# Expert-weight prefetch ahead of the capacity-overflow branch in the MoE loop

A Trainium2 kernel in Tile, reviewed for correctness before it was run.

## The reference

~~~python
import math
import jax, jax.numpy as jnp
from jax import lax
import numpy as np
D_MODEL = 1024
BATCH = 1
SEQ = 256
DEPTH = 1
ATTN_HEADS = 8
HEAD_DIM = 64
ATTN_WIDTH = ATTN_HEADS * HEAD_DIM
Q_BLOCK = 128
POOL_WINDOWS = (2, 4, 8, 16)
POOL_GROUPS = len(POOL_WINDOWS)
POOL_WIDTH = D_MODEL - ATTN_WIDTH
POOL_GROUP_DIM = POOL_WIDTH // POOL_GROUPS
IN_WIDTH = 3 * ATTN_WIDTH + ATTN_HEADS + POOL_WIDTH
N_EXPERT_GROUPS = 4
EXPERTS_PER_GROUP = 8
TOP_K_EXPERT = 2
D_EXPERT = 256
N_MOD = 6
EPS = 1e-6
NEG_INF = -1e30
FGATE_BIAS_INIT = 3.0
def rmsnorm(x, g):
    xf = x.astype(jnp.float32)
    y = xf * lax.rsqrt(jnp.mean(xf * xf, axis=-1, keepdims=True) + EPS)
    return (y * g.astype(jnp.float32)).astype(x.dtype)
def modulate(h, shift, scale):
    return h * (1.0 + scale[:, None, :]) + shift[:, None, :]
def forgetting_attention(q, k, v, log_f):
    B, S, H, dh = q.shape
    nb = S // Q_BLOCK
    qh = q.transpose(0, 2, 1, 3)
    kh = k.transpose(0, 2, 1, 3)
    vh = v.transpose(0, 2, 1, 3)
    F = jnp.cumsum(log_f, axis=1).transpose(0, 2, 1)
    q_blocks = qh.reshape(B, H, nb, Q_BLOCK, dh).transpose(2, 0, 1, 3, 4)
    fq_blocks = F.reshape(B, H, nb, Q_BLOCK).transpose(2, 0, 1, 3)
    starts = jnp.arange(nb, dtype=jnp.int32) * Q_BLOCK
    key_pos = jnp.arange(S, dtype=jnp.int32)
    scale = 1.0 / math.sqrt(dh)
    def one_block(args):
        qb, fqb, start = args
        s = jnp.einsum('bhqd,bhkd->bhqk', qb, kh).astype(jnp.float32) * scale
        s = s + fqb[..., None] - F[:, :, None, :]
        qpos = start + jnp.arange(Q_BLOCK, dtype=jnp.int32)
        causal = key_pos[None, :] <= qpos[:, None]
        s = jnp.where(causal[None, None], s, NEG_INF)
        p = jax.nn.softmax(s, axis=-1).astype(vh.dtype)
        return jnp.einsum('bhqk,bhkd->bhqd', p, vh)
    out = lax.map(one_block, (q_blocks, fq_blocks, starts))
    return out.transpose(1, 0, 3, 2, 4).reshape(B, S, H * dh)
def trailing_mean(cs, w):
    S = cs.shape[1]
    prev = jnp.pad(cs[:, :S - w], ((0, 0), (w, 0), (0, 0)))
    cnt = jnp.minimum(jnp.arange(1, S + 1), w).astype(jnp.float32)
    return (cs - prev) / cnt[None, :, None]
def multiscale_pool(u, w_pool, pool_scale):
    B, S, _ = u.shape
    ug = u.reshape(B, S, POOL_GROUPS, POOL_GROUP_DIM)
    cs = jnp.cumsum(ug.astype(jnp.float32), axis=1)
    pooled = jnp.stack(
        [trailing_mean(cs[:, :, g, :], w) for g, w in enumerate(POOL_WINDOWS)], axis=2)
    diff = (pooled - ug.astype(jnp.float32)).astype(u.dtype)
    mixed = jnp.einsum('bsgc,gcd->bsgd', diff, w_pool)
    return mixed.reshape(B, S, POOL_WIDTH) * pool_scale
def hierarchical_moe(h, w_rg, b_rg, w_re, b_re, w_gate, w_up, w_down):
    lg = jnp.matmul(h, w_rg).astype(jnp.float32) + b_rg
    pg = jax.nn.softmax(lg, axis=-1)
    top_p, top_g = lax.top_k(pg, 1)
    le = jnp.einsum('td,gde->tge', h, w_re).astype(jnp.float32) + b_re
    le_sel = jnp.take_along_axis(le, top_g[:, :, None], axis=1)[:, 0]
    ev, ei = lax.top_k(le_sel, TOP_K_EXPERT)
    ew = jax.nn.softmax(ev, axis=-1)
    e_comb = jnp.sum(jax.nn.one_hot(ei, EXPERTS_PER_GROUP, dtype=jnp.float32) * ew[..., None], axis=1)
    g_comb = jax.nn.one_hot(top_g[:, 0], N_EXPERT_GROUPS, dtype=jnp.float32) * top_p
    comb = (g_comb[:, :, None] * e_comb[:, None, :]).astype(h.dtype)
    y = jnp.zeros_like(h)
    for g in range(N_EXPERT_GROUPS):
        a = jnp.einsum('td,edf->tef', h, w_gate[g])
        b = jnp.einsum('td,edf->tef', h, w_up[g])
        act = jax.nn.silu(a) * b * comb[:, g, :, None]
        y = y + jnp.einsum('tef,efd->td', act, w_down[g])
    return y
def first_inputs(seed: int = 0) -> dict:
    key = jax.random.key(seed)
    ks = jax.random.split(key, 20)
    f32 = jnp.float32
    D, L = D_MODEL, DEPTH
    G, E, F = N_EXPERT_GROUPS, EXPERTS_PER_GROUP, D_EXPERT
    def nrm(k, shape, scale):
        return jax.random.normal(k, shape, f32) * scale
    return {
        "x": nrm(ks[0], (BATCH, SEQ, D), 1.0),
        "c": nrm(ks[1], (BATCH, D), 1.0),
        "norm_mix_g": 1.0 + nrm(ks[2], (L, D), 0.02),
        "norm_ffn_g": 1.0 + nrm(ks[3], (L, D), 0.02),
        "norm_final_g": 1.0 + nrm(ks[4], (D,), 0.02),
        "w_ada": nrm(ks[5], (L, D, N_MOD * D), 0.5 * D ** -0.5),
        "b_ada": nrm(ks[6], (L, N_MOD * D), 0.02),
        "w_in": nrm(ks[7], (L, D, IN_WIDTH), D ** -0.5),
        "b_fgate": FGATE_BIAS_INIT + nrm(ks[8], (L, ATTN_HEADS), 0.1),
        "w_pool": nrm(ks[9], (L, POOL_GROUPS, POOL_GROUP_DIM, POOL_GROUP_DIM), POOL_GROUP_DIM ** -0.5),
        "pool_scale": 1.0 + nrm(ks[10], (L, POOL_WIDTH), 0.1),
        "w_out": nrm(ks[11], (L, D, D), D ** -0.5),
        "w_router_group": nrm(ks[12], (L, D, G), D ** -0.5),
        "b_router_group": nrm(ks[13], (L, G), 0.01),
        "w_router_expert": nrm(ks[14], (L, G, D, E), D ** -0.5),
        "b_router_expert": nrm(ks[15], (L, G, E), 0.01),
        "w_expert_gate": nrm(ks[16], (L, G, E, D, F), D ** -0.5),
        "w_expert_up": nrm(ks[17], (L, G, E, D, F), D ** -0.5),
        "w_expert_down": nrm(ks[18], (L, G, E, F, D), F ** -0.5),
    }
def first_block(x, c, norm_mix_g, norm_ffn_g, norm_final_g, w_ada, b_ada, w_in, b_fgate,
              w_pool, pool_scale, w_out, w_router_group, b_router_group, w_router_expert,
              b_router_expert, w_expert_gate, w_expert_up, w_expert_down):
    B, S, D = x.shape
    split_pts = [ATTN_WIDTH, 2 * ATTN_WIDTH, 3 * ATTN_WIDTH, 3 * ATTN_WIDTH + ATTN_HEADS]
    c_act = jax.nn.silu(c)
    for l in range(DEPTH):
        mod = jnp.matmul(c_act, w_ada[l]) + b_ada[l]
        sh_m, sc_m, gt_m, sh_f, sc_f, gt_f = jnp.split(mod, N_MOD, axis=-1)
        h = modulate(rmsnorm(x, norm_mix_g[l]), sh_m, sc_m)
        proj = jnp.matmul(h, w_in[l])
        q, k, v, f_logit, u = jnp.split(proj, split_pts, axis=-1)
        q = q.reshape(B, S, ATTN_HEADS, HEAD_DIM)
        k = k.reshape(B, S, ATTN_HEADS, HEAD_DIM)
        v = v.reshape(B, S, ATTN_HEADS, HEAD_DIM)
        log_f = jax.nn.log_sigmoid(f_logit.astype(jnp.float32) + b_fgate[l].astype(jnp.float32))
        attn_out = forgetting_attention(q, k, v, log_f)
        pool_out = multiscale_pool(u, w_pool[l], pool_scale[l])
        mix = jnp.matmul(jnp.concatenate([attn_out, pool_out.astype(attn_out.dtype)], axis=-1), w_out[l])
        x = x + gt_m[:, None, :] * mix
        h = modulate(rmsnorm(x, norm_ffn_g[l]), sh_f, sc_f)
        ffn = hierarchical_moe(h.reshape(B * S, D), w_router_group[l], b_router_group[l],
                               w_router_expert[l], b_router_expert[l], w_expert_gate[l],
                               w_expert_up[l], w_expert_down[l])
        x = x + gt_f[:, None, :] * ffn.reshape(B, S, D)
    return rmsnorm(x, norm_final_g)
CHUNK = 64
SB_HEADS = 8
SB_HEAD_DIM = 64
SB_WIDTH = SB_HEADS * SB_HEAD_DIM
HG_HEADS = 4
HG_HEAD_DIM = 128
HG_WIDTH = HG_HEADS * HG_HEAD_DIM
N_BRANCH = 2
D_FF = 4 * D_MODEL
IN_COLS = 3 * SB_WIDTH + 4 * HG_WIDTH + N_BRANCH * D_MODEL
def rmsnorm_2(x, g):
    xf = x.astype(jnp.float32)
    y = xf * lax.rsqrt(jnp.mean(xf * xf, axis=-1, keepdims=True) + EPS)
    return y * g.astype(jnp.float32)
def split_heads(t, n_heads):
    b, s, w = t.shape
    return t.reshape(b, s, n_heads, w // n_heads).transpose(0, 2, 1, 3)
def merge_heads(t):
    b, h, s, d = t.shape
    return t.transpose(0, 2, 1, 3).reshape(b, s, h * d)
def stick_breaking_attention(q, k, v):
    b, h, s, dh = q.shape
    nb = s // Q_BLOCK
    scale = dh ** -0.5
    qb = q.reshape(b, h, nb, Q_BLOCK, dh).transpose(2, 0, 1, 3, 4)
    kpos = jnp.arange(s)
    def block(args):
        qi, i = args
        qpos = i * Q_BLOCK + jnp.arange(Q_BLOCK)
        z = jnp.einsum('bhqd,bhkd->bhqk', qi, k) * scale
        mask = kpos[None, :] < qpos[:, None]
        log_beta = jax.nn.log_sigmoid(z)
        log_rem = jnp.where(mask, log_beta - z, 0.0)
        between = lax.cumsum(log_rem, axis=3, reverse=True) - log_rem
        w = jnp.where(mask, jnp.exp(log_beta + between), 0.0)
        return jnp.einsum('bhqk,bhkd->bhqd', w, v)
    out = lax.map(block, (qb, jnp.arange(nb)))
    return out.transpose(1, 2, 0, 3, 4).reshape(b, h, s, dh)
def hgrn2_chunkwise(q, k, v, log_f):
    b, h, s, dk = q.shape
    dv = v.shape[-1]
    nc = s // CHUNK
    def to_chunks(t):
        return t.reshape(b, h, nc, CHUNK, t.shape[-1]).transpose(2, 0, 1, 3, 4)
    qc, kc, vc, gc = to_chunks(q), to_chunks(k), to_chunks(v), to_chunks(log_f)
    causal = jnp.arange(CHUNK)[:, None] >= jnp.arange(CHUNK)[None, :]
    def step(state, inp):
        qi, ki, vi, gi = inp
        bcum = jnp.cumsum(gi, axis=2)
        diff = bcum[:, :, :, None, :] - bcum[:, :, None, :, :]
        decay = jnp.exp(jnp.where(causal[:, :, None], diff, -jnp.inf))
        scores = jnp.einsum('bhtd,bhsd,bhtsd->bhts', qi, ki, decay)
        o = jnp.einsum('bhts,bhse->bhte', scores, vi) \
            + jnp.einsum('bhtd,bhde->bhte', qi * jnp.exp(bcum), state)
        b_last = bcum[:, :, -1:, :]
        k_dec = ki * jnp.exp(b_last - bcum)
        state = jnp.exp(b_last[:, :, 0, :])[..., None] * state \
            + jnp.einsum('bhsd,bhse->bhde', k_dec, vi)
        return state, o
    s0 = jnp.zeros((b, h, dk, dv), jnp.float32)
    _, o = lax.scan(step, s0, (qc, kc, vc, gc))
    return o.transpose(1, 2, 0, 3, 4).reshape(b, h, s, dv)
def hybrid_layer(x, layer, norm1_g, w_in, b_gate, lb_logits, hg_norm_g, w_o_sb, w_o_hg, w_out,
                 norm2_g, w_ff1, w_ff2):
    f32 = jnp.float32
    xn = rmsnorm_2(x, norm1_g[layer])
    u = xn @ w_in[layer].astype(f32)
    c = np.cumsum([SB_WIDTH, SB_WIDTH, SB_WIDTH, HG_WIDTH, HG_WIDTH, HG_WIDTH, HG_WIDTH, D_MODEL])
    q_sb, k_sb, v_sb, f_raw, i_hg, q_hg, g_hg, gate_sb, gate_hg = jnp.split(u, list(c), axis=-1)
    o_sb = stick_breaking_attention(split_heads(q_sb, SB_HEADS), split_heads(k_sb, SB_HEADS),
                                    split_heads(v_sb, SB_HEADS))
    o_sb = merge_heads(o_sb)
    lb_all = jnp.cumsum(jax.nn.softmax(lb_logits.astype(f32), axis=0), axis=0)
    lb = lb_all[layer]
    sig = jax.nn.sigmoid(f_raw)
    f = lb + (1.0 - lb) * sig
    log_f = jnp.log(f)
    k_hg = (1.0 - lb) * jax.nn.sigmoid(-f_raw)
    o_hg = hgrn2_chunkwise(split_heads(jax.nn.silu(q_hg), HG_HEADS), split_heads(k_hg, HG_HEADS),
                           split_heads(i_hg, HG_HEADS), split_heads(log_f, HG_HEADS))
    o_hg = rmsnorm_2(o_hg, hg_norm_g[layer].reshape(HG_HEADS, 1, HG_HEAD_DIM))
    o_hg = merge_heads(o_hg) * jax.nn.silu(g_hg)
    bg = b_gate[layer].astype(f32)
    g_a = jax.nn.sigmoid(gate_sb + bg[:D_MODEL])
    g_b = jax.nn.sigmoid(gate_hg + bg[D_MODEL:])
    merged = g_a * (o_sb @ w_o_sb[layer].astype(f32)) + g_b * (o_hg @ w_o_hg[layer].astype(f32))
    h = x.astype(f32) + merged @ w_out[layer].astype(f32)
    hn = rmsnorm_2(h, norm2_g[layer])
    a = jnp.square(jax.nn.relu(hn @ w_ff1[layer].astype(f32)))
    h = h + a @ w_ff2[layer].astype(f32)
    return h
def second_inputs(seed: int = 0) -> dict:
    key = jax.random.key(seed)
    ks = jax.random.split(key, 14)
    f32 = jnp.float32
    def nrm(k, shape, fan_in):
        return jax.random.normal(k, shape, f32) * (fan_in ** -0.5)
    return {
        "x": jax.random.normal(ks[0], (BATCH, SEQ, D_MODEL), f32),
        "norm1_g": 1.0 + 0.05 * jax.random.normal(ks[1], (DEPTH, D_MODEL), f32),
        "w_in": nrm(ks[2], (DEPTH, D_MODEL, IN_COLS), D_MODEL),
        "b_gate": 0.05 * jax.random.normal(ks[3], (DEPTH, N_BRANCH * D_MODEL), f32),
        "lb_logits": 0.5 * jax.random.normal(ks[4], (DEPTH + 1, HG_WIDTH), f32),
        "hg_norm_g": 1.0 + 0.05 * jax.random.normal(ks[5], (DEPTH, HG_WIDTH), f32),
        "w_o_sb": nrm(ks[6], (DEPTH, SB_WIDTH, D_MODEL), SB_WIDTH),
        "w_o_hg": nrm(ks[7], (DEPTH, HG_WIDTH, D_MODEL), HG_WIDTH),
        "w_out": nrm(ks[8], (DEPTH, D_MODEL, D_MODEL), D_MODEL),
        "norm2_g": 1.0 + 0.05 * jax.random.normal(ks[9], (DEPTH, D_MODEL), f32),
        "w_ff1": nrm(ks[10], (DEPTH, D_MODEL, D_FF), D_MODEL),
        "w_ff2": nrm(ks[11], (DEPTH, D_FF, D_MODEL), D_FF),
        "final_g": 1.0 + 0.05 * jax.random.normal(ks[12], (D_MODEL,), f32),
    }
def second_block(x, norm1_g, w_in, b_gate, lb_logits, hg_norm_g, w_o_sb, w_o_hg, w_out,
              norm2_g, w_ff1, w_ff2, final_g):
    h = x.astype(jnp.float32)
    for layer in range(DEPTH):
        h = hybrid_layer(h, layer, norm1_g, w_in, b_gate, lb_logits, hg_norm_g, w_o_sb, w_o_hg,
                         w_out, norm2_g, w_ff1, w_ff2)
    return rmsnorm_2(h, final_g).astype(x.dtype)
def setup_inputs(seed=0):
    out = dict(first_inputs(seed))
    for name, value in second_inputs(seed + 1).items():
        if name != "x":
            out[name + "_2"] = value
    return out
def reference(
    x, c, norm_mix_g, norm_ffn_g, norm_final_g, w_ada, b_ada, w_in, b_fgate, w_pool, pool_scale,
    w_out, w_router_group, b_router_group, w_router_expert, b_router_expert, w_expert_gate,
    w_expert_up, w_expert_down, norm1_g_2, w_in_2, b_gate_2, lb_logits_2, hg_norm_g_2, w_o_sb_2,
    w_o_hg_2, w_out_2, norm2_g_2, w_ff1_2, w_ff2_2, final_g_2,
):
    x = first_block(
        x, c, norm_mix_g, norm_ffn_g, norm_final_g, w_ada, b_ada, w_in, b_fgate, w_pool,
        pool_scale, w_out, w_router_group, b_router_group, w_router_expert, b_router_expert,
        w_expert_gate, w_expert_up, w_expert_down,
    )
    return second_block(
        x, norm1_g_2, w_in_2, b_gate_2, lb_logits_2, hg_norm_g_2, w_o_sb_2, w_o_hg_2, w_out_2,
        norm2_g_2, w_ff1_2, w_ff2_2, final_g_2,
    )
_drawn_inputs = setup_inputs
def setup_inputs(seed=0):
    import zlib
    import numpy as np
    out = dict(_drawn_inputs(seed))
    spreads = {}
    factors = {'norm_mix_g': 6.121,
     'norm_ffn_g': 4.22,
     'b_fgate': 47.405,
     'b_router_group': 8.0,
     'b_router_expert': 8.0,
     'b_gate_2': 6.14,
     'lb_logits_2': 3.237,
     'hg_norm_g_2': 3.585}
    for name, (base, spread) in spreads.items():
        noise = np.random.default_rng([zlib.crc32(name.encode()), seed]).standard_normal(out[name].shape)
        drawn = base * np.exp(spread * noise) if base else spread * noise
        out[name] = __import__('jax').numpy.asarray(drawn.astype(out[name].dtype))
    for name, factor in factors.items():
        out[name] = (out[name] * factor).astype(out[name].dtype)
    return out
~~~

## The kernel before

This version deadlocked:

~~~text
DeadlockException: Deadlock detected!
Tile w10_2001 (needed by I-2002, InstDMACopy from kernel.py::39) is waiting for a slot of tag 'w10' (without tag= or offset=, a tile's tag is its name) of pool 'ring2' (bufs=1); all of that tag's slots are held by w10_1975.
If the tiles on a line above must be live at the same time, raise bufs= for their tag or give some of them another tag.
  line 1510, in kernel: with tile.TileContext(nc) as tc:
~~~

Parts that the change does not touch are left out, as marked.

~~~python
from contextlib import ExitStack
from itertools import chain
import numpy as np
import concourse.bass as bass
import concourse.tile as tile
from concourse import mybir
from concourse.bass import ds
F32 = mybir.dt.float32
F32R = mybir.dt.float32r
BF = mybir.dt.bfloat16
I32 = mybir.dt.int32
AF = mybir.ActivationFunctionType
OP = mybir.AluOpType
AX = mybir.AxisListType
PSUM = bass.MemoryType.PSUM
EPS = 1e-6
C_IO, C_TG, C_TE, C_SEL, C_PRC, C_N = 0, 32, 36, 44, 52, 116
V_C, V_GM, V_GF, V_G1, V_G2, V_BG, V_PS, V_HG, V_LB, V_BF, V_BR, V_BA, V_N = 0, 8, 16, 24, 32, 40, 56, 60, 64, 72, 73, 109, 157
def nb(tag):
    return {"f3": 3, "t5": 5}.get(tag, 4)
class Stream:
    def __init__(self, nc, look):
# ... lines 23 to 33 left out
    def load_to(self, n):
        while self.n_load < min(n, len(self.srcs)):
            src, slot = self.srcs[self.n_load]
            pool, tag = self.slots[slot]
            t = pool.tile([128, 2048], F32, name=f"w{slot}", tag=tag)
# ... lines 39 to 41 left out
    def next(self):
        i = self.whole.pop(0)
        self.load_to(i + 1)
        return self.raw.pop(i)
    def split_to(self, n):
        nc = self.nc
        while len(self.parts) + self.held < n and self.halves:
            i, h = self.halves.pop(0)
            self.load_to(i + 1)
            w = self.raw[i][:, 1024 * h:1024 * h + 1024]
            if h:
                del self.raw[i]
            hi = self.split_pool.tile([128, 1024], F32R, name="whi")
            lo = self.split_pool.tile([128, 1024], F32R, name="wlo")
# ... lines 56 to 66 left out
    def unsplit(self):
        i = self.halves.pop(0)[0]
        self.halves.pop(0)
        self.load_to(i + 1)
        return self.raw.pop(i)
    def next2(self, ahead=True):
# ... lines 73 to 92 left out
SOME = (1, 1, 1, 1, 1, 3, 2, 2)
ND = 256
def body(tc, nc, ctx, a, out):
    ring = ctx.enter_context(tc.tile_pool(name="ring", bufs=1))
    hp_ = ctx.enter_context(tc.tile_pool(name="hp", bufs=1))
    cp = ctx.enter_context(tc.tile_pool(name="cp", bufs=1))
    def pad(pool, n):
        pool.tile([128, n // 4], F32, name="pad", bufs=1)
    pad(hp_, 288)
    V, S, G = nc.vector, nc.scalar, nc.gpsimd
# ... lines 103 to 112 left out
    xt = cp.tile([128, 2, 1024], F32, name="xt", tag="xt")
    nc.sync.dma_start(xt, a["x"])
    vec = cp.tile([128, V_N], F32, name="vec")
    nc.sync.dma_start(vec, a["vec"])
    cst = cp.tile([128, C_N], F32, name="cst")
    nc.sync.dma_start(cst, a["cst"])
    jp = cp.tile([128, 128], I32, name="jp")
    G.iota(jp, pattern=[[1, 128]], base=0, channel_multiplier=-1)
    ident = cp.tile([128, 128], F32, name="ident")
    V.tensor_scalar(ident, jp, 0, None, op0=OP.is_equal)
    lt = cp.tile([128, 128], F32, name="lt")
# ... lines 124 to 127 left out
    ring2 = p1.enter_context(tc.tile_pool(name="ring2", bufs=1))
    p1a = ExitStack()
    ctx.callback(p1a.close)
    wp = p1a.enter_context(tc.tile_pool(name="wp", bufs=LOOK + 1))
    q1 = p1a.enter_context(tc.tile_pool(name="q1", bufs=1))
    ps = p1a.enter_context(tc.tile_pool(name="ps", bufs=1, space=PSUM))
    pad(wp, 32)
    wf = q1.tile([128, 8, 8], F32, name="wf")
    nc.sync.dma_start(wf, a["w_f"])
    wpl = q1.tile([128, 4, 128], F32, name="wpl")
    wr = cp.tile([128, 8, 36], F32, name="wr")
# ... lines 139 to 152 left out
    ones = cp.tile([128, 1], F32, name="ones")
    V.memset(ones, 1.0)
    identb = q1.tile([128, 128], BF, name="identb")
    V.tensor_copy(identb, ident)
    cmb = q1.tile([128, 128], BF, name="cmb")
    V.tensor_scalar(cmb, lt, -1e30, None, op0=OP.mult)
    selb = q1.tile([128, 8], BF, name="selb")
    V.tensor_copy(selb, cst[:, C_SEL:C_SEL + 8])
    ltb = cp.tile([128, 128], BF, name="ltb")
    V.tensor_copy(ltb, lt)
    ones32 = q1.tile([128, 32], F32, name="ones32")
    V.memset(ones32, 1.0)
    onesb = cp.tile([128, 128], BF, name="onesb")
    V.memset(onesb, 1.0)
    cT = vec[:, V_C:V_C + 8]
    ce = q1.tile([128, 8], F32, name="ce")
# ... lines 169 to 171 left out
    cs = q1.tile([128, 8, 32], F32, name="cs")
# ... lines 173 to 175 left out
    lb = cp.tile([128, 4], F32, name="lb")
    olb = cp.tile([128, 4], F32, name="olb")
    le_ = q1.tile([128, 2, 4], F32, name="le_")
# ... lines 179 to 187 left out
    def inv_sqrt(dst, v, pool, n):
        w = pool.tile([128, n], F32, name="isw", bufs=2)
        u = pool.tile([128, n], F32, name="isu", bufs=2)
# ... lines 191 to 195 left out
    def rms_scale(dst, src, pool, sq):
        ss = pool.tile([128, 2], F32, name="ss")
# ... lines 198 to 206 left out
    xn = cp.tile([128, 2, 1024], F32, name="xn")
    r1 = q1.tile([128, 2], F32, name="r1")
# ... lines 209 to 211 left out
    def transposed(ps, tag, src):
        r = []
        for c2 in range(4):
            pt = ps.tile([128, 2, 256], F32, name="ptr", tag=tag, bufs=nb(tag))
# ... lines 216 to 222 left out
    modT = cp.tile([128, 6, 8], F32, name="modT")
    def ada_first():
        last = None
        for d in range(9):
            if d < 8:
                w = st.next()
                pa = ps.tile([128, 512], F32, name="pa", tag="m", bufs=2)
# ... lines 230 to 232 left out
                mr = q1.tile([128, 256], F32, name="mr", bufs=2)
# ... lines 234 to 241 left out
    def ada_next(g):
        j4 = lambda x: x.rearrange("p (j c) -> p j c", j=4)
        acc = j4(xn.rearrange("p t d -> p (t d)"))
        p = ps.tile([128, 512], F32, name="pa", tag="m", bufs=2)
# ... lines 246 to 256 left out
        mr = q1.tile([128, 512], F32, name="mr2")
        S.activation(mr, p, AF.Copy)
        yield
        p = ps.tile([128, 4, 128], F32, name="pa", tag="m", bufs=2)
# ... lines 261 to 267 left out
    wfh = q1.tile([128, 8, 8], F32R, name="wfh")
    wfl = q1.tile([128, 8, 8], F32R, name="wfl")
    V.tensor_copy(wfh, wf)
    V.tensor_tensor(wfl, wf, wfh.bitcast(F32), op=OP.subtract)
    def evac_split(pool, src, hi, lo, scale=1.0, bias=None, v=0):
        t = pool.tile([128, 256], F32, name="evt", bufs=3)
# ... lines 274 to 287 left out
    A1 = q1.tile([128, 8], F32, name="A1")
    hT = hp_.tile([128, 8, 256], F32R, name="hT", tag="hT")
    hL = hp_.tile([128, 8, 256], F32R, name="hL", tag="hL")
# ... lines 291 to 297 left out
    kT = q1.tile([128, 4, 256], F32, name="kT", tag="kT")
    vt = q1.tile([128, 2, 512], F32, name="vt")
    F3 = q1.tile([128, 256], BF, name="F3")
    G.memset(F3, 0.0)
    catH = q1.tile([128, 8, 256], F32R, name="catH")
    catL = q1.tile([128, 8, 256], F32R, name="catL")
    pf = ps.tile([128, 256], F32, name="pf", tag="a", bufs=4)
    for k in range(8):
        mmx(pf[0:8], (wfh[:, k], wfl[:, k]), (hT[:, k], hL[:, k]), start=(k == 0), stop=(k == 7))
    fz = q1.tile([8, 256], F32, name="fz", tag="mr", bufs=2)
    S.activation(fz, pf[0:8], AF.Identity, bias=vec[0:8, V_BF:V_BF + 1])
    fa = q1.tile([8, 256], F32, name="fa", tag="mr", bufs=2)
# ... lines 310 to 313 left out
    fF = q1.tile([8, 256], F32, name="fF")
# ... lines 315 to 319 left out
    def feat(w, dst, scale=1.0):
        p = ps.tile([128, 256], F32, name="pp", tag="a", bufs=4)
# ... lines 322 to 331 left out
    for i in range(2):
        pv = [ps.tile([128, 256], F32, name="pv", tag="a", bufs=4) for t in range(2)]
# ... lines 334 to 343 left out
    def pooled(g):
        s = up[g]
        for i in range(g + 1):
            n = 1 << i
            s_ = q1.tile([128, 272], F32, name="s1") if i % 2 else scr2[:, 768:1040]
# ... lines 349 to 351 left out
        df = q1.tile([128, 16], F32, name="df")
# ... lines 353 to 357 left out
    def pool_out(g):
        p = ps.tile([128, 256], F32, name="ppo", tag="a", bufs=4)
# ... lines 360 to 362 left out
    scr = q1.tile([128, 2048], F32, name="scr", tag="scr")
    scr2 = q1.tile([128, 1040], F32, name="scr2", tag="scr2")
# ... lines 365 to 367 left out
    SL = (slice(256, 384), slice(0, 256))
    sc, mxs, prob, PT = {}, {}, {}, {}
    def scores(hp):
        pair = (2 * hp, 2 * hp + 1)
        for h in pair:
            sc[h] = ps.tile([128, 384], F32, name="s", tag="s", bufs=2)
# ... lines 374 to 384 left out
        for h in pair:
            s_ = sc[h]
            mx = q1.tile([128, 4], F32, name="mx", bufs=4)
# ... lines 388 to 402 left out
    def turned(hp):
        for h in (2 * hp, 2 * hp + 1):
            p_ = prob.pop(h)
            pt = ps.tile([128, 384], F32, name="pT", tag="a", bufs=4)
# ... lines 407 to 414 left out
    def values(hp):
        po = ps.tile([128, 256], F32, name="po", tag="a", bufs=4)
# ... lines 417 to 423 left out
    for i in range(4):
# ... lines 425 to 434 left out
        up[3 - i] = q1.tile([128, 272], F32, name="up", bufs=2)
# ... lines 436 to 443 left out
    def rows_of(ps, tag, m, dst):
        pgs = []
        for h in range(2):
            p = ps.tile([128, 4, 128], F32, name="pgb", tag=tag, bufs=4)
# ... lines 448 to 454 left out
    ss2 = cp.tile([128, 2, 2], F32, name="ss2")
    def residual(acc, gain, dst, h, t, pool, ss):
        c = slice(512 * h, 512 * h + 512)
        m = pool.tile([128, 512], F32, name="rm", tag=("vt", "kT")[t])
# ... lines 459 to 464 left out
    def row_product(ps, tag, actT, n_k, st, hook=None, last=0):
        acc = [ps.tile([128, 512], F32, name="acc", tag=tag, bufs=nb(tag)) for _ in range(2)]
# ... lines 467 to 486 left out
    def row_norm(ss, pool, r, n=2):
        ms = pool.tile([128, n], F32, name="ms", bufs=2)
# ... lines 489 to 491 left out
    A2 = cp.tile([128, 8], F32, name="A2")
    SH2 = mod(3)
    def token_block(pool, ps, tag, h2T, t):
        for b in range(2):
            pt = ps.tile([128, 4, 128], F32, name="pn", tag=tag, bufs=4)
# ... lines 497 to 507 left out
    def turned1(t, h):
        pt = ps.tile([128, 4, 128], F32, name="pn", tag="a", bufs=4)
# ... lines 510 to 517 left out
    gbf = cp.tile([128, 1024], F32, name="gbf", tag="gbf")
    br = q1.tile([128, 36], F32, name="br")
    pb = ps.tile([128, 36], F32, name="pb", tag="s", bufs=2)
    pl = ps.tile([128, 2, 36], F32, name="pl", tag="s", bufs=2)
# ... lines 522 to 526 left out
    def between():
# ... lines 528 to 531 left out
        elif n == 1:
            pool_out(0)
            values(3)
            gb.append(q1.tile([128, 1040], F32, name="gb", tag="scr2")[:, 0:1024])
# ... lines 536 to 541 left out
    def after(acc=None):
# ... lines 543 to 550 left out
        elif n == 1:
            xT.append(q1.tile([128, 2048], F32, name="x1T", tag="scr").rearrange("p (d t) -> p d t", d=8))
# ... lines 553 to 566 left out
    r2 = row_norm(ss2, q1, cp.tile([128, 2], F32, name="r2"))
    next(gate5)
    L = cp.tile([128, 2, 36], F32, name="L")
# ... lines 570 to 578 left out
    ring3 = pr.enter_context(tc.tile_pool(name="ring3", bufs=1, side="right", reuse_waits="tile"))
    extra = (11, 12, 13, 14, 17, 18, 19)
    st.slots.update({i: (ring3, f"w{i}") for i in extra if i != 18})
    n_pre = len(st.srcs)
    slots = [9, 15, 16, 5, 7, 2, 1, 0, 3, 6, 4, 8, 10]
    n_s, n_x = len(slots), len(extra)
# ... lines 585 to 595 left out
    q2 = p2.enter_context(tc.tile_pool(name="q2", bufs=1, reuse_waits="tile"))
    def rt(shape, name, dt=F32):
        return q2.tile([128] + shape, dt, name=name)
# ... lines 599 to 615 left out
        yield
        V.tensor_tensor(o, o, b[..., None].to_broadcast(full), op=OP.is_equal)
    lg = L[:, :, 0:4]
    LE = L[:, :, 4:36].rearrange("p t (g e) -> p t g e", g=4)
    eg, tp = rt([2, 4], "eg"), rt([2], "tp")
    ga = first_best(lg, [2, 4], cst[:, C_TG:C_TG + 4], "g")
    fa = first_best(LE, [2, 4, 8], cst[:, C_TE:C_TE + 8], "a")
    og, gm = next(ga)
    o1, m1 = next(fa)
    V.tensor_tensor(eg, lg, bc(gm, 4), op=OP.subtract)
    S.activation(eg, eg, AF.Exp)
    merge(fa, ga)
    le2 = rt([2, 4, 8], "le2")
    V.scalar_tensor_tensor(le2, o1, -1e38, LE, op0=OP.mult, op1=OP.add)
    V.tensor_reduce(tp, eg, axis=AX.X, op=OP.add)
    fb = first_best(le2, [2, 4, 8], cst[:, C_TE:C_TE + 8], "b")
    o2, m2 = next(fb)
    ed = rt([2, 4], "ed")
    V.tensor_tensor(ed, m2, m1, op=OP.subtract)
    S.activation(ed, ed, AF.Exp)
    og8 = og[:, :, :, None].to_broadcast([128, 2, 4, 8])
    wt = rt([2, 2, 4], "wt")
    def weights():
        V.tensor_tensor(o1, o1, og8, op=OP.mult)
        yield
        V.scalar_tensor_tensor(wt[:, 0], ed, 1.0, bc(tp, 4), op0=OP.add, op1=OP.mult)
        yield
        V.reciprocal(wt[:, 0], wt[:, 0])
        yield
        V.tensor_tensor(wt[:, 1], wt[:, 0], ed, op=OP.mult)
    merge(fb, weights())
    V.tensor_tensor(o2, o2, og8, op=OP.mult)
    selb2 = rt([2, 4, 8], "sel", BF)
    V.tensor_tensor(selb2, o1, o2, op=OP.add)
    pm = p2.enter_context(tc.tile_pool(name="pm", bufs=1, space=PSUM, reuse_waits="tile"))
    pacc = [[pm.tile([128, 512], F32, name="y", tag="y", bufs=4) for h in range(2)] for t in range(2)]
    for t in range(2):
        for h in range(2):
            mm(pacc[t][h], ident, xt[:, t, 512 * h:512 * h + 512], start=True, stop=False)
    sv = selb2.rearrange("p t g e -> p t (g e)")
    prk = pm.tile([128, 3, 32], F32, name="prk", tag="t", bufs=4)
    mm(prk[:, 0], ltb, sv[:, 0], start=True, stop=True)
    mm(prk[:, 1], onesb, sv[:, 0], start=True, stop=False)
    mm(prk[:, 1], ltb, sv[:, 1], start=False, stop=True)
    mm(prk[:, 2], onesb, sv[:, 0], start=True, stop=False)
    mm(prk[:, 2], onesb, sv[:, 1], start=False, stop=True)
    for o, i in ((o1, 0), (o2, 1)):
        V.tensor_tensor(o, o, wt[:, i][..., None].to_broadcast([128, 2, 4, 8]), op=OP.mult)
    val = rt([2, 32], "val")
    V.scalar_tensor_tensor(val, prk[:, 0:2], 1.0, sv, op0=OP.add, op1=OP.mult)
    V.tensor_scalar(val, val, -1.0, None, op0=OP.add)
    comb = rt([2, 4, 8], "comb")
    most = rt([1], "most")
    mosti = rt([1], "mosti", I32)
    cv = comb.rearrange("p t g e -> p t (g e)")
    hg, pw = {}, {}
    slot_of = {}
    def gather(g):
        P = slot_of[g] = q2.tile([128, 2, 4, 32], F32, name="P", bufs=2)
        vb = val[:, :, 4 * g:4 * g + 4]
        V.tensor_tensor(P, vb[:, :, :, None].to_broadcast([128, 2, 4, 32]),
                        cst[:, None, None, C_IO:C_IO + 32].to_broadcast([128, 2, 4, 32]), op=OP.is_equal)
        Pf = P.rearrange("p t e c -> p t (e c)")
        hg[g] = q2.tile([128, 8, 128], F32, name="hg", tag="hg", bufs=2)
        pgs = []
        for b in range(2):
            pg = pm.tile([128, 4, 128], F32, name="pg", tag="t", bufs=4)
            for d in range(4):
                for t in range(2):
                    mm(pg[:, d], xn[:, t, 512 * b + 128 * d:512 * b + 128 * d + 128], Pf[:, t], start=(t == 0), stop=(t == 1))
            pgs.append(pg)
        if g == 0:
            V.tensor_tensor(comb, o1, o2, op=OP.add)
            V.tensor_reduce(most, prk[:, 2], axis=AX.X, op=OP.max)
            V.tensor_copy(mosti, most)
        for b, pg in enumerate(pgs):
            for d in range(4):
                c = 4 * b + d
                if b:
                    S.activation(hg[g][:, c], pg[:, d], AF.Identity, scale=A2[:, c:c + 1], bias=SH2[:, c:c + 1])
                else:
                    V.tensor_scalar(hg[g][:, c], pg[:, d], A2[:, c:c + 1], SH2[:, c:c + 1], op0=OP.mult, op1=OP.add)
    def spread(g):
        P = slot_of.pop(g)
        Pw = q2.tile([128, 2, 4, 32], F32, name="Pw", bufs=2)
        cb = cv[:, :, 4 * g:4 * g + 4]
        V.tensor_tensor(Pw, P, cb[:, :, :, None].to_broadcast([128, 2, 4, 32]), op=OP.mult)
        pt = pm.tile([128, 256], F32, name="ppw", tag="t", bufs=4)
        for t in range(2):
            nc.tensor.transpose(pt[:, 128 * t:128 * t + 128], Pw[:, t].rearrange("p e c -> p (e c)"), ident)
        pw[g] = q2.tile([128, 256], F32, name="pw", bufs=2)
        V.tensor_copy(pw[g], pt)
    gather(0)
    st.load_to(n_pre + n_s + n_x)
    def scatter(g, h, o):
        for t in range(2):
            mm(pacc[t][h], pw[g][:, 128 * t:128 * t + 128], o, start=False, stop=(g == 7))
    ss3 = cp.tile([128, 2, 2], F32, name="ss3")
    ss4 = cp.tile([128, 2, 2], F32, name="ss4")
    def gained(h, t):
        V.tensor_tensor(xt[:, t, 512 * h:512 * h + 512], pacc[t][h], gain[:, 512 * h:512 * h + 512], op=OP.mult)
    def squares3(h, t):
        jk = q2.tile([128, 512], F32, name="jk", tag="O", bufs=3)
        S.activation(jk, pacc[t][h], AF.Square, scale=1.0 / 32.0, accum_out=ss3[:, t, h:h + 1])
    def turn(ps, tag, h, t, x_, gcol):
        pt = ps.tile([128, 4, 128], F32, name="ptr", tag=tag, bufs=nb(tag))
        for c in range(4):
            d = 4 * h + c
            nc.tensor.transpose(pt[:, c], xt[:, t, 128 * d:128 * d + 128], ident)
        g = vec[:, gcol + 4 * h:gcol + 4 * h + 4]
        def out():
            V.tensor_tensor(x_, pt, g[:, :, None].to_broadcast([128, 4, 128]), op=OP.mult)
        return out
    def split(h, t, x_, hi, lo, v):
        o = (slice(None), slice(4 * h, 4 * h + 4), slice(128 * t, 128 * t + 128))
        S.activation(hi[o], x_, AF.Copy)
        (V if v else G).tensor_tensor(lo[o], x_, hi[o].bitcast(F32), op=OP.subtract)
    def beyond():
        rv = nc.values_load(mosti[0:1, 0:1], min_val=0, max_val=256)
        with tc.If(rv > 32):
            with tc.tile_pool(name="qo", bufs=1, side="right", reuse_waits="tile") as qo:
                cov = qo.tile([128, 2, 32], F32, name="cov")
                V.scalar_tensor_tensor(cov, val, 31.5, cv, op0=OP.is_ge, op1=OP.mult)
                h2T = qo.tile([128, 8, 256], F32, name="h2T")
                for t in range(2):
                    token_block(qo, pm, "t", h2T, t)
                with tc.For_i(0, 8, 1) as gi:
                    for j in range(4):
                        pgu = [pm.tile([128, 256], F32, name="pguo", tag="t", bufs=4) for _ in range(4)]
                        for kh in range(2):
                            w = qo.tile([128, 4, 512], F32, name="wo", tag="wo")
                            nc.gpsimd.dma_start(w, a["w_gu"][ds(gi, 1), 4 * kh:4 * kh + 4, :, 512 * j:512 * j + 512].rearrange("o k p c -> p (o k) c"))
                            for k in range(4):
                                for m in range(4):
                                    mm(pgu[m], w[:, k, 128 * m:128 * m + 128], h2T[:, 4 * kh + k],
                                       start=(kh + k == 0), stop=(kh == 1 and k == 3))
                        sg = qo.tile([128, 512], F32, name="sg")
                        ao = qo.tile([128, 2, 256], F32, name="ao")
                        for f in range(2):
                            x_ = sg[:, 256 * f:256 * f + 256]
                            S.activation(x_, pgu[f], AF.Silu)
                            V.tensor_tensor(ao[:, f], pgu[2 + f], x_, op=OP.mult)
                        w = qo.tile([128, 2, 2, 512], F32, name="wo", tag="wo")
                        for f in range(2):
                            for h in range(2):
                                nc.gpsimd.dma_start(w[:, f, h], a["w_dn"][ds(gi, 1), 2 * h + f, :, 512 * j:512 * j + 512].rearrange("o p c -> p (o c)"))
                        for t in range(2):
                            for h in range(2):
                                py = pm.tile([128, 512], F32, name="pyo", tag="t", bufs=4)
                                for f in range(2):
                                    mm(py, ao[:, f, 128 * t:128 * t + 128], w[:, f, h], start=(f == 0), stop=(f == 1))
                                c = slice(512 * h, 512 * h + 512)
                                V.tensor_tensor(sg, py, gbf[:, c], op=OP.mult)
                                V.tensor_scalar(sg, sg, cov[:, t, j:j + 1], None, op0=OP.mult)
                                mm(pacc[t][h], ident, sg, start=False, stop=False)
                    nx = qo.tile([128, 2, 32], F32, name="nx")
                    V.tensor_copy(nx, cov)
                    V.tensor_copy(cov[:, :, 0:28], nx[:, :, 4:32])
    xg = xn.rearrange("p t (d m) -> p (t d) m", m=256)
    O = {}
    xt = cp.tile([128, 2, 1024], F32, name="x2", tag="xt")
    for g in range(8):
        pgu = pm.tile([128, 512], F32, name="pgu", tag="t", bufs=4)
        for k in range(8):
            w = st.next()
            if g and k == 4:
                scatter(g - 1, 0, O.pop((g - 1, 0)))
            for j in range(4):
                mm(pgu[32 * j:32 * j + 32], hg[g][:, k, 32 * j:32 * j + 32], w[:, 512 * j:512 * j + 512],
                   start=(k == 0), stop=(k == 7))
        act = q2.tile([128, 256], F32, name="act", bufs=2)
        S.activation(act, pgu[:, 0:256], AF.Silu)
        V.tensor_tensor(act, pgu[:, 256:512], act, op=OP.mult)
        if g == 2:
            pr.close()
            st.load_to(n_pre + 46)
            beyond()
            wp3 = ctx.enter_context(tc.tile_pool(name="wp3", bufs=LOOK3 + 1, side="right", reuse_waits="tile"))
            st.split_pool, st.look = wp3, LOOK3
            gp = p2.enter_context(tc.tile_pool(name="gp", bufs=1, side="right", reuse_waits="tile"))
            gain = gp.tile([128, 1024], F32, name="gain")
            for h in range(2):
                pt = pm.tile([128, 4, 128], F32, name="pgn", tag="t", bufs=4)
                for c in range(4):
                    nc.tensor.transpose(pt[:, c], vec[:, V_G1 + 4 * h + c:V_G1 + 4 * h + c + 1].to_broadcast([128, 128]), ident)
                S.activation(gain[:, 512 * h:512 * h + 512], pt.rearrange("p c d -> p (c d)"), AF.Copy)
        if g == 7:
            nat()
        if g:
            scatter(g - 1, 1, O.pop((g - 1, 1)))
        if g == 0:
            spread(0)
        if g < 7:
            gather(g + 1)
            spread(g + 1)
        pt = pm.tile([128, 2, 128], F32, name="pat", tag="t", bufs=4)
        for f in range(2):
            nc.tensor.transpose(pt[:, f], act[:, 128 * f:128 * f + 128], ident)
        aT = q2.tile([128, 2, 128], F32, name="aT", bufs=2)
        V.tensor_copy(aT, pt)
        for h in range(2):
            pd = pm.tile([128, 512], F32, name="pd", tag="t", bufs=4)
            for f in range(2):
                w = st.next()
                for j in range(4):
                    mm(pd[32 * j:32 * j + 32], aT[:, f, 32 * j:32 * j + 32], w[:, 512 * j:512 * j + 512],
                       start=(f == 0), stop=(f == 1))
                if (g, h, f) == (7, 1, 0):
                    scatter(7, 0, O.pop((7, 0)))
                    for t in range(2):
                        gained(0, t)
                        squares3(0, t)
            if (g, h) == (7, 1):
                st.load_to(st.n_load + 4)
                outs = [turn(pm, "t", 0, t, xg[:, 0:4, 128 * t:128 * t + 128], V_G1) for t in range(2)]
            O[g, h] = q2.tile([128, 512], F32, name="O", bufs=3)
            V.tensor_tensor(O[g, h], pd, gbf[:, 512 * h:512 * h + 512], op=OP.mult)
    hT = hp_.tile([128, 8, 256], F32R, name="hT", tag="hT")
    hL = hp_.tile([128, 8, 256], F32R, name="hL", tag="hL")
    w = st.unsplit()
    wh, wl = (st.split_pool.tile([128, 2, 512], F32R, name=n) for n in ("whi", "wlo"))
    w_ = w.rearrange("p (i c) -> p i c", i=2)[:, :, 512:1024]
    S.activation(wh, w_, AF.Copy)
    G.tensor_tensor(wl, w_, wh.bitcast(F32), op=OP.subtract)
    scatter(7, 1, O.pop((7, 1)))
    for f in outs:
        f()
    for t in range(2):
        gained(1, t)
        squares3(1, t)
    p2.close()
    p1.close()
    p3 = ExitStack()
    ctx.callback(p3.close)
    q3 = p3.enter_context(tc.tile_pool(name="q3", bufs=1, reuse_waits="tile"))
    pad(q3, 736)
    p4 = ExitStack()
    ctx.callback(p4.close)
    q4 = p4.enter_context(tc.tile_pool(name="q4", bufs=1, reuse_waits="tile"))
    pq = p3.enter_context(tc.tile_pool(name="pq", bufs=1, space=PSUM, side="right", reuse_waits="tile"))
    hgm = q4.tile([128, 450], I32, name="hgm")
    nc.sync.dma_start(hgm, a["hgm"])
    pend, done = [], []
    def later(f=None):
        due = pend[:] if len(done) > 2 else []
        del pend[:len(due)]
        then = [g() for g in due]
        st.split_to(st.look)
        for g in then:
            g = g() if callable(g) else None
            if callable(g):
                pend.append(g)
        if f:
            pend.append(f)
    def feat3(w, act, k0=0, n_k=8):
        p = pq.tile([128, 256], F32, name="pp", tag="f3", bufs=3)
        for k in range(n_k):
            mmx(p, sub(w, slice(None), slice(128 * (k0 + k), 128 * (k0 + k) + 128)), (act[0][:, k], act[1][:, k]),
                start=(k == 0), stop=(k == n_k - 1))
        return p
    def token_rows(dst):
        for i in range(2):
            pv = pq.tile([128, 2, 256], F32, name="pv", tag="f3", bufs=3)
            for kh in range(2):
                w = st.next2(False)
                for k in range(4 * kh, 4 * kh + 4):
                    for t in range(2):
                        mmx(pv[:, t], (hT[:, k, 128 * t:128 * t + 128], hL[:, k, 128 * t:128 * t + 128]),
                            sub(w, slice(None), slice(256 * (k % 4), 256 * (k % 4) + 256)), start=(k == 0 and t == 0), stop=(k == 7 and t == 1))
                if kh == 0:
                    later()
                    yield
            def out(pv=pv, c=slice(256 * i, 256 * i + 256)):
                for t in range(2):
                    S.activation(dst[:, t, c], pv[:, t], AF.Copy, scale=r34[:, t:t + 1])
            later(out)
            yield
    H = (hT, hL)
    early = []
    def part(i, k0, k1):
        for k in range(k0, k1):
            if k < 4:
                mm(early[i], w[:, 1024 * i + 128 * k:1024 * i + 128 * k + 128], xg[:, k], start=(k == 0), stop=False)
            else:
                c = slice(128 * (k - 4), 128 * (k - 3))
                mmx(early[i], (wh[:, i, c], wl[:, i, c]), (hT[:, k], hL[:, k]), start=False, stop=(k == 7))
    for i in range(2):
        early.append(pq.tile([128, 2, 256], F32, name="pe", tag="t5", bufs=5)[:, 0])
        part(i, 0, 2)
        if i == 0:
            outs = [turn(pq, "t5", 1, t, xg[:, 4:8, 128 * t:128 * t + 128], V_G1) for t in range(2)]
            for f in outs:
                f()
        part(i, 2, 4)
    nones = q4.tile([128, 128], F32, name="nones")
    G.memset(nones, -1.0)
    def split1(h, t, e):
        split(h, t, xg[:, 4 * h:4 * h + 4, 128 * t:128 * t + 128], hT, hL, e)
    split1(0, 0, 0)
    split1(1, 0, 1)
    split1(1, 1, 1)
    st.pool_lo = True
    st.split_to(1)
    def squares4(h, t):
        x_ = xt[:, t, 512 * h:512 * h + 512]
        jk = q4.tile([128, 512], F32, name="jk", tag=("vt", "kT")[h])
        if h:
            S.activation(jk, x_, AF.Square, scale=1.0 / 32.0, accum_out=ss4[:, t, h:h + 1])
        else:
            V.scalar_tensor_tensor(jk, x_, 1.0 / 1024.0, x_, op0=OP.mult, op1=OP.mult, accum_out=ss4[:, t, h:h + 1])
    squares4(0, 0)
    split1(0, 1, 1)
    st.split_to(2)
    st.pool_lo = False
    squares4(0, 1)
    for t in range(2):
        squares4(1, t)
    v34 = cp.tile([128, 2, 2], F32, name="v34")
    r34 = cp.tile([128, 2, 2], F32, name="r34")
    V.scalar_tensor_tensor(v34[:, 1], ss3[:, :, 0], EPS, ss3[:, :, 1], op0=OP.add, op1=OP.add)
    V.scalar_tensor_tensor(v34[:, 0], v34[:, 1], EPS, ss4[:, :, 0], op0=OP.mult, op1=OP.add)
    V.tensor_tensor(v34[:, 0], v34[:, 0], ss4[:, :, 1], op=OP.add)
    inv_sqrt(r34.rearrange("p n t -> p (n t)"), v34.rearrange("p n t -> p (n t)"), cp, 4)
    r3, r34 = r34[:, 1], r34[:, 0]
    dg = q4.tile([128, 2, 128], F32, name="dg", tag="sp")
    for t in range(2):
        V.tensor_scalar(dg[:, t], ident, r34[:, t:t + 1], -1.0, op0=OP.mult, op1=OP.mult)
    rb = cp.tile([128, 256], F32, name="rb")
    def scaled():
        for t in range(2):
            V.tensor_scalar(xt[:, t], xt[:, t], r3[:, t:t + 1], None, op0=OP.mult)
    def product():
        i = len(done)
        done.append(i)
        if i < 2:
            part(i, 4, 8)
            return early[i]
        p = feat3(st.next2(False), H)
        if i == 2:
            prb = pq.tile([128, 256], F32, name="prb", tag="t5", bufs=5)
            mm(prb, nones, dg.rearrange("p t d -> p (t d)"), start=True, stop=True)
            S.activation(rb, prb, AF.Copy)
        return p
    gq = q4.tile([128, 4, 256], F32, name="gq", tag="gq")
    gk = q4.tile([128, 4, 256], F32, name="gk")
    gb_ = q4.tile([128, 4, 256], F32, name="gb_")
    iv = q4.tile([128, 2, 512], F32, name="iv")
    sg = q4.tile([128, 4, 256], F32, name="sg")
    qT = q4.tile([128, 4, 256], F32, name="qT2")
    kT = q4.tile([128, 4, 256], F32, name="kT2")
    vt = q4.tile([128, 2, 512], F32, name="vt2")
    gA = q3.tile([128, 8, 256], F32, name="gA", tag="gA")
    gB = q3.tile([128, 8, 256], F32, name="gB", tag="gB")
    pad(q4, 992)
    osH = q4.tile([128, 4, 256], F32R, name="osH")
    osL = q4.tile([128, 4, 256], F32R, name="osL")
    def f_raw(h):
        p = product()
        def out():
            z = q4.tile([128, 256], F32, name="sgt", bufs=2)
# ... lines 976 to 985 left out
    def silu(dst):
        p = product()
        def out():
            z = q4.tile([128, 256], F32, name="sgt", bufs=2)
# ... lines 990 to 1012 left out
    kt = q4.tile([128, 4, 256], F32, name="kt", tag="kt")
    qt = q4.tile([128, 4, 256], F32, name="qt", tag="qt")
    b = q4.tile([128, 4, 256], F32, name="b")
    AT = q4.tile([128, 2, 4, 128], F32, name="AT")
    AX_ = q4.tile([128, 4, 128], F32, name="AX_")
# ... lines 1018 to 1026 left out
    def pairs(k_, q_, t, tq=None):
        p = pq.tile([128, 4, 128], F32, name="pA", tag="t5", bufs=5)
# ... lines 1029 to 1032 left out
    def h_same():
        p = pq.tile([128, 4, 4], F32, name="pA", tag="t5", bufs=5)
        x_ = q4.tile([128, 4, 4], F32, name="same")
# ... lines 1036 to 1063 left out
    def h_pairs(lv):
        m = 1 << lv
        p = pq.tile([128, 8, 64], F32, name="pB", tag="t5", bufs=5)
# ... lines 1067 to 1077 left out
    eB = q4.tile([128, 4, 2], F32, name="eB")
# ... lines 1079 to 1093 left out
    sh = q4.tile([128, 2, 4], F32, name="sh")
    rh = q4.tile([128, 2, 4], F32, name="rh")
    def h_out():
        for t in range(2):
            p = pq.tile([128, 4, 128], F32, name="pO", tag="t5", bufs=5)
# ... lines 1099 to 1104 left out
        sq = q4.tile([128, 128], F32, name="sq")
# ... lines 1106 to 1115 left out
    def h_gated(h):
        if h == 0:
            oh.append(q4.tile([128, 4, 256], F32R, name="ohH", tag="kt"))
            oh.append(q4.tile([128, 4, 256], F32R, name="ohL", tag="qt"))
        p = pq.tile([128, 256], F32, name="pOt", tag="t5", bufs=5)
# ... lines 1121 to 1123 left out
        t_ = q4.tile([128, 256], F32, name="sgt", bufs=2)
# ... lines 1125 to 1129 left out
    nui_, nones_ = (q4.tile([128, 128], F32R, name=n) for n in ("nui", "nones_"))
# ... lines 1131 to 1136 left out
    def s_logits(hp):
        zs = []
        for j in range(2):
            z = pq.tile([128, 384], F32, name="z", tag="t5", bufs=5)
# ... lines 1141 to 1145 left out
        l = q4.tile([128, 2, 384], F32, name="l", tag="l")
# ... lines 1147 to 1150 left out
        x_ = q4.tile([128, 2, 384], F32, name="sp", tag="sp")
        lw[hp] = q4.tile([128, 2, 384], F32, name="lw", bufs=2)
# ... lines 1153 to 1157 left out
        hi = q4.tile([128, 2, 384], F32R, name="spH", tag="l")
        lo = cp.tile([128, 2, 384], F32R, name="spL", tag="gbf")
# ... lines 1160 to 1162 left out
    def s_weights(hp):
        c0 = pq.tile([128, 2, 256], F32, name="c", tag="t5", bufs=5)
        c1 = pq.tile([128, 2, 128], F32, name="c", tag="t5", bufs=5)
# ... lines 1166 to 1175 left out
    def s_values(hp):
        po = pq.tile([128, 256], F32, name="po2", tag="t5", bufs=5)
# ... lines 1178 to 1240 left out
    mH = hp_.tile([128, 8, 256], F32R, name="mH", tag="hT")
    mL = hp_.tile([128, 8, 256], F32R, name="mL", tag="hL")
# ... lines 1243 to 1265 left out
    ss5 = cp.tile([128, 2, 2], F32, name="ss5")
    ss6 = cp.tile([128, 2, 3], F32, name="ss6")
    G.memset(ss6[:, 0, 1:2], 0.0)
    nH = q3.tile([128, 8, 256], F32R, name="nH", tag="gA")
    nL = q3.tile([128, 8, 256], F32R, name="nL", tag="gB")
    def turn2(h, t, add=None):
        x_ = (q5 if h + t == 2 else q4).tile([128, 4, 128], F32, name="xg", tag=("gq", "gk", "sg", "xg")[2 * h + t])
# ... lines 1273 to 1298 left out
    q5 = p3.enter_context(tc.tile_pool(name="q5", bufs=1, reuse_waits="tile"))
    pad(q5, 64)
    gain = q5.tile([128, 1024], F32, name="gain2")
    nc.scalar.dma_start(gain, a["gain"][1:2].to_broadcast([128, 1024]))
    hid = {}
    def ff1(b, first=0):
        aH = q5.tile([128, 8, 256], F32R, name="aH", bufs=2)
        aL = q5.tile([128, 8, 256], F32R, name="aL", bufs=2)
# ... lines 1307 to 1309 left out
        def out(f, p):
            r = q5.tile([128, 256], F32, name="re", bufs=3)
            s = q5.tile([128, 256], F32, name="rs", bufs=3)
# ... lines 1313 to 1319 left out
        for f in range(first):
            w = st.next2(False)
            st.held = f + 1
            early.append((pq.tile([128, 256], F32, name="pp", tag="f3", bufs=3), w))
# ... lines 1324 to 1336 left out
    def ff2(b):
        act = hid.pop(b)
        if b == 0:
            facc.extend([pq.tile([128, 512], F32, name="fy", tag="t5", bufs=5) for h in range(2)] for t in range(2))
# ... lines 1341 to 1373 left out
        for c in range(2):
            p = pq.tile([128, 256], F32, name="pp", tag="f3", bufs=3)
# ... lines 1376 to 1389 left out
    f2 = cp.tile([128, 2], F32, name="f2")
    ov = out.rearrange("(t p) d -> p t d", p=128)
    def squares(t, c, m, n):
        jk = q5.tile([128, 512], F32, name="jk", bufs=2)
# ... lines 1394 to 1402 left out
    def scale(t):
        v = cp.tile([128, 5], F32, name="v6", bufs=2)
# ... lines 1405 to 1502 left out
def kernel(**inputs):
# ... lines 1504 to 1507 left out
    aps = {k: nc.dram_tensor("in_" + k, v.shape, mybir.dt.from_np(v.dtype), kind="ExternalInput").ap() for k, v in arrays.items()}
    out = nc.dram_tensor("out", (256, 1024), F32, kind="ExternalOutput").ap()
# ... lines 1510 to 1514 left out
~~~

## The change

The MoE loop streams 96 weight tiles, twelve per expert group, through a ring of SBUF slots. In trip `g == 2` the extra slots of `ring3` are given back and their space is reused by the overflow branch and later by the split pool. Before the branch, the stream queues as many weight loads as the remaining slots should take, so that the DMA queues have work while the branch is evaluated. The change sets how far this prefetch reaches.

~~~diff
--- before.py
+++ after.py
@@ -787,9 +787,9 @@
         S.activation(act, pgu[:, 0:256], AF.Silu)
         V.tensor_tensor(act, pgu[:, 256:512], act, op=OP.mult)
         if g == 2:
             pr.close()
-            st.load_to(n_pre + 46)
+            st.load_to(n_pre + 44)
             beyond()
             wp3 = ctx.enter_context(tc.tile_pool(name="wp3", bufs=LOOK3 + 1, side="right", reuse_waits="tile"))
             st.split_pool, st.look = wp3, LOOK3
             gp = p2.enter_context(tc.tile_pool(name="gp", bufs=1, side="right", reuse_waits="tile"))
~~~

## The check

The check is the build for the chip, then a run in the instruction-level simulator with its race detector on. The run must end, and the outputs must be finite and agree with the reference within bounds. The ways it can end:

A. it passes
B. a data race: two accesses to the same memory (SBUF, PSUM or DRAM) that nothing orders, a PSUM bank conflict among them
C. a semaphore race: a wait that different increments can meet, or an increment or clear that is not ordered with a wait and can change what the wait sees
D. deadlock or hang: instructions wait on each other for ever, whether the build finds the cycle, the simulator stops, or the run times out
E. NaN or inf turns up in an output or on the way
F. wrong values: finite, but they differ from the reference by more than the check allows
G. a read of memory that was never written or still holds another tile's data, or an access out of bounds
H. the build refuses the kernel: no space, an operand or instruction that the hardware rules do not allow, or a check of the builder such as low-precision accumulation
I. the chip stops the program with an error

## The review, before the run

**Prefetch depth against ring slots (the riskiest place).** Each trip calls `st.next()` 8 times in the `k` loop and 4 times in the `h`, `f` loops. When `g == 2` reaches `pr.close()`, 12 + 12 + 8 = 32 MoE tiles are consumed, indices 0 to 31. `next` runs only `self.load_to(i + 1)`, and the 20 loads of `st.load_to(n_pre + n_s + n_x)` are long past. So `n_load` stands at `n_pre + 32`.

Everything emitted before `tc.If(rv > 32)` must be schedulable without help from matmuls behind it. Tiles 32 and later are read only behind it. After `ring3` closes, 13 entries of `slots` remain, so loads 32 to 44 fit and load 45 does not.

The tool message agrees with this count. `w10_2001` is followed by `I-2002`, so a load takes two ids. The distance to `w10_1975` is 26, or 13 loads. In the old range 32 to 45, only the pair 32 and 45 is 13 apart. Entry 12 of `slots` is 10, which fits tile 12, then 32, then 45 in slot `w10`.

With `n_pre + 44` the loads are 32 to 43, twelve tiles in twelve different slots. Their former holders are tile 12 and tiles 20 to 30, all read before the branch. The message names only `w10`, so the scheduler had already placed loads 32 to 44. The new list is a strict prefix of that.

**Loads after the branch.** Tiles 32 to 35 feed the rest of `g == 2`, and 36 to 43 feed the `k` loop of `g == 3`. Tile 44 is loaded by its own `next()`. Its slot belonged to tile 31, read at `k == 7` of `g == 2`. Tile 45 takes `w10` after tile 32 is read at `h == 0, f == 0`. Each later load waits on a tile 13 places earlier, whose reader precedes it in code. No cycle.

**End of the loop.** `st.load_to(st.n_load + 4)` at `(7, 1)` is relative. All 96 tiles have been loaded and consumed by then, whatever the earlier prefetch. Its slot map is unchanged, but part of it is in omitted lines.

**PSUM at the branch.** `pm` has 4 `y` and 4 `t` buffers, the full 8 banks. `beyond` needs four `pguo` tiles at once. The `pgu` of trip 2 was read by the Silu activation and by the multiply into `act`. The previous `pd` tiles were read into `O`, the `pg` tiles into `hg`, and `prk` last in `gather(0)`. All four `t` buffers can be free.

**Accumulation.** `pacc` opens with `start=True` from `ident` and `xt`. The branch and `scatter` add with `start=False`, and `g == 7` stops. Each of the four accumulators has its own bank, so no other group clears its written bits, which the Trainium skill's PSUM page gives as cleared per bank and quadrant.

**Space and reuse.** `qo`, `wp3` and `gp` reuse the right side after `ring3` closes, with `reuse_waits="tile"`. `qo` closes inside the branch before `wp3` opens. `gp` opens after `wp3` and closes first, in `p2.close()`. No size changes.

**Races.** Tile orders a slot's next DMA behind its previous readers. Two fewer early loads remove no dependency, and no manual semaphore is involved.

**Values.** Source order and consumption order are the same, so each `next()` returns the same weights. Router weights compute `1 / ((1 + ed) * tp)` and its product with `ed`, which matches the two softmaxes. Ranks of 32 and above go through `cov` in the branch.

**Least trust.** The slot table lies in omitted lines, and the old build stopped at this point. A second stall, or an unrelated fault further down, would not have shown. Nothing visible after the branch supports one. The depth is also one below the limit of 45, a small loss of prefetch only.

Chances: A 0.77, B 0.03, C 0.01, D 0.08, E 0.01, F 0.04, G 0.02, H 0.03, I 0.01.

Forecast: A

## The result

The version gave wrong values.

~~~text
output 0 (1, 256, 1024): relative error 7.595e-02 (under 2e-2 is asked for); farthest at (0, 78, 76): -1.5413674116134644 for -2.0685532093048096
~~~

## The repair

A later version passed the same check. Against the failing version:

~~~diff
--- before.py
+++ after.py
@@ -701,18 +701,20 @@
         cb = cv[:, :, 4 * g:4 * g + 4]
         V.tensor_tensor(Pw, P, cb[:, :, :, None].to_broadcast([128, 2, 4, 32]), op=OP.mult)
         pt = pm.tile([128, 256], F32, name="ppw", tag="t", bufs=4)
         for t in range(2):
             nc.tensor.transpose(pt[:, 128 * t:128 * t + 128], Pw[:, t].rearrange("p e c -> p (e c)"), ident)
         pw[g] = q2.tile([128, 256], F32, name="pw", bufs=2)
         V.tensor_copy(pw[g], pt)
     gather(0)
     st.load_to(n_pre + n_s + n_x)
+    grow = q2.tile([8, 128], F32, name="grow")
+    nc.scalar.dma_start(grow, a["gain"][0:1].rearrange("o (c n) -> (o c) n", c=8))
     def scatter(g, h, o):
         for t in range(2):
             mm(pacc[t][h], pw[g][:, 128 * t:128 * t + 128], o, start=False, stop=(g == 7))
     ss3 = cp.tile([128, 2, 2], F32, name="ss3")
     ss4 = cp.tile([128, 2, 2], F32, name="ss4")
     def gained(h, t):
         V.tensor_tensor(xt[:, t, 512 * h:512 * h + 512], pacc[t][h], gain[:, 512 * h:512 * h + 512], op=OP.mult)
     def squares3(h, t):
         jk = q2.tile([128, 512], F32, name="jk", tag="O", bufs=3)
@@ -791,19 +793,19 @@
             st.load_to(n_pre + 44)
             beyond()
             wp3 = ctx.enter_context(tc.tile_pool(name="wp3", bufs=LOOK3 + 1, side="right", reuse_waits="tile"))
             st.split_pool, st.look = wp3, LOOK3
             gp = p2.enter_context(tc.tile_pool(name="gp", bufs=1, side="right", reuse_waits="tile"))
             gain = gp.tile([128, 1024], F32, name="gain")
             for h in range(2):
                 pt = pm.tile([128, 4, 128], F32, name="pgn", tag="t", bufs=4)
                 for c in range(4):
-                    nc.tensor.transpose(pt[:, c], vec[:, V_G1 + 4 * h + c:V_G1 + 4 * h + c + 1].to_broadcast([128, 128]), ident)
+                    mm(pt[:, c], ident[0:8, 4 * h + c:4 * h + c + 1].to_broadcast([8, 128]), grow, start=True, stop=True)
                 S.activation(gain[:, 512 * h:512 * h + 512], pt.rearrange("p c d -> p (c d)"), AF.Copy)
         if g == 7:
             nat()
         if g:
             scatter(g - 1, 1, O.pop((g - 1, 1)))
         if g == 0:
             spread(0)
         if g < 7:
             gather(g + 1)
~~~

## Which parts matter

Each of these was run through the same check:

- only the part of the repair at lines 710 to 710 (from `def scatter(g, h, o):`) of the failing version: gave wrong values, as before

## Why

The fault is in the `g == 2` block, a few lines below the changed one. There `gain` is filled from `vec[:, V_G1 + 4 * h + c:V_G1 + 4 * h + c + 1].to_broadcast([128, 128])` by `nc.tensor.transpose`. The layout is right: `in.T @ identity` puts the column `vec[n, V_G1 + 4h + c]` on every output partition as a row. What is wrong is the vector it carries.

Follow `gain`. `gained` writes `xt` as `pacc[t][h]` times `gain`. Here `pacc` is the first block's residual sum, seeded from `xt` through `ident`. `r3` comes from `ss3`, the squares of `pacc`, and `scaled` multiplies `xt` by `r3`. So `xt` becomes the output of `rmsnorm(x, norm_final_g)`, and `gain` has to be `norm_final_g`.

`turn` transposes `xt` after `gained` and before `scaled`, and multiplies by `vec[:, gcol + 4 * h:gcol + 4 * h + 4]`. All the calls shown pass `V_G1`. That is the second block's first norm, whose gain is `norm1_g_2`. The formula for `r34`, built from `ss3` and `ss4`, confirms two norms in a row.

The reference applies two different vectors there. The failing version applies the `V_G1` columns twice.

The column table agrees. `V_GM, V_GF, V_G1, V_G2` give four gain groups of eight columns, but the reference has six gain vectors of 1024. The other two fit `a["gain"]`, whose row `[1:2]` is loaded as `gain2` near the end. Row 0 is left for `norm_final_g`.

The size fits too. `norm_final_g` is 1 + 0.02 times a normal draw and `norm1_g_2` is 1 + 0.05 times one, and `factors` scales neither. Swapping them gives an elementwise error of about sqrt(0.02² + 0.05²) = 0.054. It sits on the residual stream and on everything computed from it. The run reports 7.595e-02, the same order. How it grows to that figure, or to the single farthest element, was not worked out.

The change from `n_pre + 46` to `n_pre + 44` did not cause this. It removed the deadlock, and the outputs were compared for the first time in the versions shown. The passing version keeps `n_pre + 44`.

In the repair, the new `mm` line cures the fault. `ident[0:8, 4h + c]` broadcast to [8, 128] selects row `4h + c` of `grow`, so every partition of `pt[:, c]` receives elements 128(4h + c) to 128(4h + c) + 127 of `a["gain"]` row 0. The `grow` tile and its DMA only supply that data. The part run that added them alone still gave wrong values, because nothing read `grow`. This is a real cure: the right vector now enters the arithmetic.

The repair changed both the source and the instruction, and no run separates them. A transpose of the right vector laid out as columns was not run. The source is the better explanation, because with the old source `norm_final_g` enters nowhere in the shown path. The host packing of `vec` and `gain` is in omitted lines, so the contents of each row are inferred.

## On a chip

This fault would give wrong output on a chip too and would itself raise no error, because the code multiplies by the wrong gain vector. This rests on the code and the reference; no chip run is shown.

## The review in hindsight

The stall analysis held for the depth of 44: the build and run got past the old deadlock, and the repair keeps `n_pre + 44`.

The miss is in **Values**: "Source order and consumption order are the same, so each `next()` returns the same weights." It went on to the router weights and the ranks of 32 and above, then stopped. That argument shows only that the change altered no values. It assumed the code around it already computed the reference, yet the version before had deadlocked in the build and had no checked output.

The review did note that "an unrelated fault further down, would not have shown", but closed it with "Nothing visible after the branch supports one." Something visible did. Eight lines after `beyond()`, `gain` is filled from `V_G1`, and both shown groups of `turn` calls pass `V_G1` again. The reference has `norm_final_g` and then `norm1_g` at that point. Following `gain` into `gained`, `scaled` and `turn` would have shown one vector used twice. Counting four gain groups in the `V_` table against six gain vectors would have raised the question of where the other two enter.

## What to carry to other kernels

When a version only clears a deadlock, the deadlocked version gave no evidence about the numerics behind it, so check the whole path against the reference and not just the changed line. List every weight or gain vector of the reference and find every place in the kernel where each enters. A vector used in place of another of the same shape can give finite wrong values, which shape, slot and bank checks do not look at.
